# A change to a kernel

A Trainium2 kernel in Tile for eight cores. Each change is traced through the code before it is run; then its result is given, and at the end why.

## The inputs

From the reference program:

~~~python
D_MODEL = 1024
BATCH = 1
SEQ = 256
DEPTH = 1
HEAD_DIM = 64
N_MOBA_HEADS = 8
N_FOX_HEADS = 8
MOBA_WIDTH = N_MOBA_HEADS * HEAD_DIM
FOX_WIDTH = N_FOX_HEADS * HEAD_DIM
MOBA_BLOCK = 256
MOBA_TOPK = 3
Q_CHUNK = 128
ROPE_THETA = 500000.0
ROPE_DIM = HEAD_DIM // 4
D_FF = 11 * D_MODEL // 4
CONV_WIDTH = 3
NORM_EPS = 1e-6
N_BRANCH = 2
NEG_INF = -1e30
IN_SPLITS = (MOBA_WIDTH, MOBA_WIDTH, MOBA_WIDTH, FOX_WIDTH, FOX_WIDTH, FOX_WIDTH, N_FOX_HEADS, N_BRANCH * D_MODEL)
IN_COLS = sum(IN_SPLITS)
kernel_name = "hybrid_moba_fox_gated_convffn"
_drawn_inputs = setup_float32
def setup_float32(seed: int = 0) -> dict:
    key = jax.random.key(0)
    ks = jax.random.split(key, 18)
    f32 = jnp.float32
    def nrm(k, shape, scale):
        return jax.random.normal(k, shape, f32) * scale
    def gain(k, shape):
        return 1.0 + 0.02 * jax.random.normal(k, shape, f32)
    return {
        "x": nrm(ks[0], (BATCH, SEQ, D_MODEL), 1.0),
        "attn_norm_g": gain(ks[1], (DEPTH, D_MODEL)),
        "w_in": nrm(ks[2], (DEPTH, D_MODEL, IN_COLS), D_MODEL ** -0.5),
        "b_forget": nrm(ks[3], (DEPTH, N_FOX_HEADS), 0.1),
        "b_gate": nrm(ks[4], (DEPTH, N_BRANCH, D_MODEL), 0.1),
        "moba_q_norm_g": gain(ks[5], (DEPTH, HEAD_DIM)),
        "moba_k_norm_g": gain(ks[6], (DEPTH, HEAD_DIM)),
        "fox_q_norm_g": gain(ks[7], (DEPTH, HEAD_DIM)),
        "fox_k_norm_g": gain(ks[8], (DEPTH, HEAD_DIM)),
        "w_branch_moba": nrm(ks[9], (DEPTH, MOBA_WIDTH, D_MODEL), MOBA_WIDTH ** -0.5),
        "w_branch_fox": nrm(ks[10], (DEPTH, FOX_WIDTH, D_MODEL), FOX_WIDTH ** -0.5),
        "w_out": nrm(ks[11], (DEPTH, D_MODEL, D_MODEL), D_MODEL ** -0.5),
        "ffn_norm_g": gain(ks[12], (DEPTH, D_MODEL)),
        "w_ffn_up": nrm(ks[13], (DEPTH, D_MODEL, 2 * D_FF), D_MODEL ** -0.5),
        "ffn_conv_w": nrm(ks[14], (DEPTH, CONV_WIDTH, D_FF), CONV_WIDTH ** -0.5),
        "ffn_conv_b": nrm(ks[15], (DEPTH, D_FF), 0.02),
        "w_ffn_down": nrm(ks[16], (DEPTH, D_FF, D_MODEL), D_FF ** -0.5),
    }
def setup_float32(seed=0):
    import zlib
    import numpy as np
    out = dict(_drawn_inputs(seed))
    spreads = {}
    factors = {'attn_norm_g': 4.832,
     'b_forget': 3.153,
     'b_gate': 3.687,
     'moba_q_norm_g': 8.0,
     'moba_k_norm_g': 8.0,
     'fox_q_norm_g': 8.0,
     'fox_k_norm_g': 8.0,
     'ffn_norm_g': 4.056,
     'ffn_conv_b': 5.646}
    for name, (base, spread) in spreads.items():
        noise = np.random.default_rng([zlib.crc32(name.encode()), seed]).standard_normal(out[name].shape)
        drawn = base * np.exp(spread * noise) if base else spread * noise
        out[name] = __import__('jax').numpy.asarray(drawn.astype(out[name].dtype))
    for name, factor in factors.items():
        out[name] = (out[name] * factor).astype(out[name].dtype)
    return out
def setup_inputs():
    return {k: jnp.asarray(v).astype(jnp.bfloat16) for k, v in setup_float32(0).items()}
~~~

## The kernel

This version passes the check below. Lines that stand in the diff are not repeated here, as marked.

~~~python
import numpy as np
from concourse import mybir, bass
import concourse.tile as tile
GROUPS = [list(range(8))]
BF = mybir.dt.bfloat16
F16 = mybir.dt.float16
F32 = mybir.dt.float32
ALU = mybir.AluOpType
ACT = mybir.ActivationFunctionType
X = mybir.AxisListType.X
NEG = -1e30
# ... lines 12 to 18 stand in the diff
        "w_branch_moba": (None, None, c),
        "w_branch_fox": (None, None, c),
        "w_out": (None, None, c),
        "w_ffn_down": (None, None, c),
        "ffn_conv_w": (None, None, c),
        "ffn_conv_b": (None, c),
        "ffn_norm_g": (None, c),
        "b_gate": (None, None, c),
        "b_forget": (None, c),
    }
def kernel(tc, ins, outs):
    nc = tc.nc
    ds = bass.ds
    x = ins["x"][0]
    w_in = ins["w_in"][0]
    pos = np.arange(256, dtype=np.float64)
    inv = 500000.0 ** (-np.arange(8, dtype=np.float64) * 2.0 / 16.0)
    ang = pos[:, None] * inv[None, :]
    cs = np.concatenate([np.cos(ang), np.cos(ang), -np.sin(ang), np.sin(ang)], axis=1)
    rope_np = np.ascontiguousarray(cs.reshape(2, 128, 32).transpose(1, 0, 2)).astype(np.float32)
    rope_dram = nc.inline_tensor(rope_np, name="rope_tab")
# ... lines 40 to 46 stand in the diff
        def T(shape, dt, name):
            return sb.tile(shape, dt, name=name)
        def bank(dt=F32):
# ... lines 50 to 107 stand in the diff
        rope = T([128, 2, 32], F32, "rope")
# ... lines 109 to 301 stand in the diff
        SLOT = "R p f -> S p R f"
        with tc.collective(replica_groups=GROUPS, shared_outs=[b[:] for b in bufs], sems=len(bufs)) as cc:
            def gather(dst, src, pat, sizes=None):
# ... lines 305 to 343 stand in the diff
                for b in range(2):
                    for j in range(4):
# ... lines 346 to 433 stand in the diff
~~~

## The check

Each version is built for the chip and then run in the instruction-level simulator with its race detector on. The run must end, and the outputs must be finite and agree with the reference within bounds. A version can fail by a data race, a semaphore race, a deadlock, NaN or inf, wrong values, a read of memory that it has not written, or a refusal by the build. The simulator fills memory that was never written with NaN and refuses most reads of bytes that still belong to an earlier tile. Tile gives a tile its slot at its first write; tiles of one tag take their slots in the order in which the code first writes them, while other ready work may be reordered; a deadlock over slots is found when the kernel is built. The race detector takes semaphore waits and drains, with what follows from them, as order. Queue order serves between TensorE's matmuls and transposes, except in the row-tile case below; on another engine it does not order a compute instruction's write after an earlier compute instruction's read, whatever the distance. It also counts as data races, when nothing orders them, two engines on one PSUM bank and 32-partition quadrant, reads included; two matmuls from different row tiles of one tiling mode into one bank and quadrant; and two Pool instructions in which different Q7 cores both read or both write the same 16 partitions, the cores being counted from each operand's start partition. A wait on an engine's compute instruction covers its earlier compute instructions. Most reads of SBUF or PSUM bytes last written under another tensor's name are refused, padding included.

## Change 1, to the kernel above

~~~diff
--- before.py
+++ after.py
@@ -12,7 +12,6 @@
 EPS = 1e-6
 FW = 352
 CH = [(0, 128), (128, 128), (256, 96)]
-NQ = 417
 def input_shard_spec():
     c = ("core_a", "core_b", "hbm")
     return {
@@ -40,7 +39,7 @@
     with (
         tc.tile_pool(name="sb", bufs=1) as sb,
         tc.tile_pool(name="wk", bufs=2) as wk,
-        tc.tile_pool(name="ps", bufs=7, space=bass.MemoryType.PSUM) as ps,
+        tc.tile_pool(name="ps", bufs=6, space=bass.MemoryType.PSUM) as ps,
         tc.tile_pool(name="pw", bufs=1, space=bass.MemoryType.PSUM) as pw,
         tc.manual_schedule(),
     ):
@@ -50,58 +49,67 @@
             return ps.tile([128, 512 if dt == F32 else 1024], dt, tag="ps", name="ps")
         V, A, G, PE = nc.vector, nc.scalar, nc.gpsimd, nc.tensor
         ts, tt, stt = V.tensor_scalar, V.tensor_tensor, V.scalar_tensor_tensor
+        xt = T([128, 2, 1024], BF, "xt")
+        for t in range(2):
+            A.dma_start(out=xt[:, t, :], in_=x[t * 128:(t + 1) * 128, :])
+        A.preload_act_table_set("natural_log_exp_and_others")
         pid = nc.sync.partition_id()
-        xt = T([128, 2, 1024], BF, "xt")
-        for t in range(2):
-            nc.sync.dma_start(out=xt[:, t, :], in_=x[t * 128:(t + 1) * 128, :])
+        dma = nc.sync.dma_start
         w_in_k = w_in.rearrange("(k p) c -> p k c", p=128)
-        wqr = T([128, 8, 385], BF, "wqr")
+        wq = T([128, 8, 384], BF, "wq")
         for k in range(8):
-            nc.sync.dma_start(
-                out=wqr[:, k, 0:384].rearrange("p (j c) -> p j c", j=6),
-                in_=w_in[k * 128:(k + 1) * 128, 0:3072].rearrange("p (j c) -> p j c", j=6)[:, :, ds(pid * 64, 64)],
-            )
-            if k == 3:
-                nc.sync.dma_start(out=wqr[:, :, 384:385], in_=w_in_k[:, :, ds(pid + 3072, 1)])
+            dma(out=wq[:, k].rearrange("p (j c) -> p j c", j=6),
+                in_=w_in[k * 128:(k + 1) * 128, 0:3072].rearrange("p (j c) -> p j c", j=6)[:, :, ds(pid * 64, 64)])
+        wf = T([128, 8, 1], BF, "wf")
+        dma(out=wf[:], in_=w_in_k[:, :, ds(pid + 3072, 1)])
         wgr = T([128, 2, 8, 128], BF, "wgr")
         for b in range(2):
-            nc.sync.dma_start(out=wgr[:, b], in_=w_in_k[:, :, ds(pid * 128 + 3080 + 1024 * b, 128)])
+            dma(out=wgr[:, b], in_=w_in_k[:, :, ds(pid * 128 + 3080 + 1024 * b, 128)])
         wbr = T([128, 2, 4, 128], BF, "wbr")
         for b, nm in enumerate(("w_branch_moba", "w_branch_fox")):
-            nc.sync.dma_start(out=wbr[:, b], in_=ins[nm][0].rearrange("(p j) c -> p j c", j=4))
+            dma(out=wbr[:, b], in_=ins[nm][0].rearrange("(p j) c -> p j c", j=4))
         xs = T([128, 2, 128], BF, "xs")
-        nc.sync.dma_start(out=xs[:], in_=x.rearrange("(t p) d -> p t d", p=128)[:, :, ds(pid * 128, 128)])
+        dma(out=xs[:], in_=x.rearrange("(t p) d -> p t d", p=128)[:, :, ds(pid * 128, 128)])
         wo = T([128, 8, 128], BF, "wo")
-        nc.sync.dma_start(out=wo[:], in_=ins["w_out"][0].rearrange("(p k) c -> p k c", k=8))
+        dma(out=wo[:], in_=ins["w_out"][0].rearrange("(p k) c -> p k c", k=8))
         wup = T([128, 8, 2, FW], BF, "wup")
         w_up_k = ins["w_ffn_up"][0].rearrange("(k p) (b c) -> p k b c", p=128, b=2)
-        for k0 in range(0, 8, 2):
+        def load_up(k0, b):
+            dma(out=wup[:, k0:k0 + 2, b], in_=w_up_k[:, k0:k0 + 2, b, ds(pid * FW, FW)])
+        for k0 in (0, 2):
             for b in range(2):
-                nc.sync.dma_start(out=wup[:, k0:k0 + 2, b], in_=w_up_k[:, k0:k0 + 2, b, ds(pid * FW, FW)])
+                load_up(k0, b)
         wd = T([128, 3, 8, 128], BF, "wd")
-        w_dn = ins["w_ffn_down"][0].rearrange("(r f) c -> f r c", r=8)
-        for j, (o, n) in enumerate(CH):
-            nc.sync.dma_start(out=wd[0:n, j], in_=w_dn[o:o + n])
+        w_dn = ins["w_ffn_down"][0].rearrange("(r f) c -> r f c", r=8)
+        def load_down(j):
+            o, n = CH[j]
+            dma(out=wd[:, j, 0:n // 16], in_=w_dn[:, o:o + n].rearrange("r (e i) c -> r e (i c)", e=16))
+        def hold(*tiles):
+            for a in tiles:
+                V.memset(a, 0.0)
         junk = T([128, 512], BF, "junk")
         V.memset(junk[:], 0.0)
         pjunk = pw.tile([128, 512], F32, name="pjunk")
         def warm(n, w=512):
             for _ in range(n):
                 PE.matmul(pjunk[:, 0:w], lhsT=junk[:, 0:128], rhs=junk[:, 0:w], start=True, stop=True)
-        A.preload_act_table_set("natural_log_exp_and_others")
         oneb = T([128, 128], BF, "oneb")
         V.memset(oneb[:], 1.0)
         onef = T([128, 128], F32, "onef")
         V.memset(onef[:], 1.0)
         vpad = T([128, 2, 2, 128], BF, "vpad")
         V.memset(vpad[:], 0.0)
-        epst = T([128, 1], F32, "epst")
-        V.memset(epst[:], EPS)
+        epst = T([128, 3], F32, "epst")
+        V.memset(epst[:, 0:1], EPS)
+        V.memset(epst[:, 1:2], 64 * EPS)
+        V.memset(epst[:, 2:3], -0.5)
         s1 = T([8, 128], BF, "s1")
         G.dma_start(out=s1[:], in_=ins["attn_norm_g"][0].rearrange("(k p) -> k p", p=128))
+        idh = T([128, 128], F16, "idh")
+        G.memset(idh[:], 1.0)
+        G.affine_select(out=idh[:], in_=idh[:], pattern=[[-1, 128]], compare_op=ALU.is_equal, fill=0.0, base=0, channel_multiplier=1)
         idb = T([128, 128], BF, "idb")
-        G.memset(idb[:], 1.0)
-        G.affine_select(out=idb[:], in_=idb[:], pattern=[[-1, 128]], compare_op=ALU.is_equal, fill=0.0, base=0, channel_multiplier=1)
+        G.tensor_copy(out=idb[:], in_=idh[:])
         gains = T([128, 2, 2, 64], BF, "gains")
         for h, j, nm in ((0, 0, "moba_q_norm_g"), (0, 1, "moba_k_norm_g"), (1, 0, "fox_q_norm_g"), (1, 1, "fox_k_norm_g")):
             G.dma_start(out=gains[:, h, j, :], in_=ins[nm][0:1, :].to_broadcast([128, 64]))
@@ -109,193 +117,131 @@
         G.dma_start(out=rope[:], in_=rope_dram[:, :, :])
         bfg = T([128, 1], BF, "bfg")
         G.dma_start(out=bfg[:], in_=ins["b_forget"][0:1, :].to_broadcast([128, 1]))
-        idh = T([128, 128], F16, "idh")
-        G.tensor_copy(out=idh[:], in_=idb[:])
+        gtab = T([128, 2, 2, 2, 64], F32, "gtab")
+        stab = T([128, 2, 2, 16], F32, "stab")
+        for t in range(2):
+            G.tensor_copy(out=gtab[:, t, :, 0], in_=gains[:, :, 0])
+            G.tensor_scalar(out=gtab[:, t, :, 1], in0=gains[:, :, 1], scalar1=8.0, scalar2=None, op0=ALU.mult)
+            for u in range(2):
+                G.tensor_tensor(out=stab[:, t, :, u * 8:u * 8 + 8], in0=gtab[:, t, 0, :, 8 - u * 8:16 - u * 8],
+                                in1=rope[:, t, 16 + u * 8:24 + u * 8].unsqueeze(1).to_broadcast([128, 2, 8]), op=ALU.mult)
+            G.tensor_tensor(out=gtab[:, t, 0, :, 0:16], in0=gtab[:, t, 0, :, 0:16],
+                            in1=rope[:, t, 0:16].unsqueeze(1).to_broadcast([128, 2, 16]), op=ALU.mult)
+        bff = T([128, 2], F32, "bff")
+        G.tensor_scalar(out=bff[:, 0:1], in0=bfg[:], scalar1=1.0, scalar2=None, op0=ALU.mult)
+        G.tensor_scalar(out=bff[:, 1:2], in0=bfg[:], scalar1=-1.0, scalar2=None, op0=ALU.mult)
+        ut = T([128, 2, 128], BF, "ut")
+        G.memset(ut[:], 1.0)
+        G.affine_select(out=ut[:, 0], in_=ut[:, 0], pattern=[[1, 128]], compare_op=ALU.is_ge, fill=0.0, base=0, channel_multiplier=-1)
         msk = T([128, 256], BF, "msk")
         G.memset(msk[:], 0.0)
         G.affine_select(out=msk[:, 128:256], in_=msk[:, 128:256], pattern=[[-1, 128]], compare_op=ALU.is_ge, fill=NEG, base=0, channel_multiplier=1)
-        gtab = T([128, 2, 2, 2, 64], F32, "gtab")
-        stab = T([128, 2, 2, 16], F32, "stab")
-        for t in range(2):
-            V.tensor_copy(out=gtab[:, t, :, 0], in_=gains[:, :, 0])
-            ts(out=gtab[:, t, :, 1], in0=gains[:, :, 1], scalar1=8.0, scalar2=None, op0=ALU.mult)
-            for u in range(2):
-                tt(out=stab[:, t, :, u * 8:u * 8 + 8], in0=gtab[:, t, 0, :, 8 - u * 8:16 - u * 8],
-                   in1=rope[:, t, 16 + u * 8:24 + u * 8].unsqueeze(1).to_broadcast([128, 2, 8]), op=ALU.mult)
-            tt(out=gtab[:, t, 0, :, 0:16], in0=gtab[:, t, 0, :, 0:16],
-               in1=rope[:, t, 0:16].unsqueeze(1).to_broadcast([128, 2, 16]), op=ALU.mult)
-        warm(5)
-        xT = T([128, 8, 256], BF, "xT")
-        xsq = wk.tile([128, 1024], BF, tag="xsq", name="xsq")
-        ssx = T([128, 2], F32, "ssx")
-        s1p = bank(BF)
-        sT = T([128, 8], F32, "sT")
-        for t in range(2):
-            for q in range(2):
-                pt = bank(BF)
-                for k in range(4 * q, 4 * q + 4):
-                    PE.transpose(pt[:, (k - 4 * q) * 128:(k - 4 * q + 1) * 128], xt[:, t, k * 128:(k + 1) * 128], idb[:])
-                if t == 0 and q == 0:
-                    PE.transpose(s1p[:, 0:8], s1[:], idb[0:8, 0:8])
-                    V.tensor_copy(out=sT[:], in_=s1p[:, 0:8])
-                dst = xT[:, 4 * q:4 * q + 4, t * 128:(t + 1) * 128]
-                src = pt[:, 0:512].rearrange("p (k s) -> p k s", k=4)
-                if q:
-                    A.copy(out=dst, in_=src)
-                else:
-                    V.tensor_copy(out=dst, in_=src)
-        for t in range(2):
-            A.activation(out=xsq[:], in_=xt[:, t, :], func=ACT.Square, accum_out=ssx[:, t:t + 1])
-        wq = T([128, 8, NQ], F16, "wq")
-        pj = [bank() for _ in range(2)]
-        for k in range(8):
-            sk = sT[:, k:k + 1]
-            ts(out=wq[:, k, 0:385], in0=wqr[:, k], scalar1=sk, scalar2=None, op0=ALU.mult)
-            for u in range(2):
-                G.tensor_scalar(
-                    out=wq[:, k, 385:417].rearrange("p (j c) -> p j c", j=2)[:, :, u * 8:u * 8 + 8],
-                    in0=wqr[:, k, 0:128].rearrange("p (j c) -> p j c", j=2)[:, :, 8 - u * 8:16 - u * 8],
-                    scalar1=sk, scalar2=None, op0=ALU.mult)
-            for t in range(2):
-                PE.matmul(pj[t][:, 0:NQ], lhsT=xT[:, k, t * 128:(t + 1) * 128], rhs=wq[:, k], start=k == 0, stop=k == 7)
-        msx = T([128, 2], F32, "msx")
-        ts(out=msx[:], in0=ssx[:], scalar1=1.0 / 1024, scalar2=EPS, op0=ALU.mult, op1=ALU.add)
-        epq = T([128, 2], F32, "epq")
-        ts(out=epq[:], in0=msx[:], scalar1=64 * EPS, scalar2=None, op0=ALU.mult)
-        lnx = T([128, 2], F32, "lnx")
-        rs = T([128, 2], F32, "rs")
-        A.activation(out=lnx[:], in_=msx[:], func=ACT.Ln)
-        A.activation(out=rs[:], in_=lnx[:], func=ACT.Exp, scale=-0.5)
-        bff = T([128, 1], F32, "bff")
-        V.tensor_copy(out=bff[:], in_=bfg[:])
-        ut = T([128, 2, 128], BF, "ut")
-        G.memset(ut[:], 1.0)
-        G.affine_select(out=ut[:, 0], in_=ut[:, 0], pattern=[[1, 128]], compare_op=ALU.is_ge, fill=0.0, base=0, channel_multiplier=-1)
         s1b = T([3, 128], BF, "s1b")
         G.dma_start(out=s1b[0:2, :], in_=ins["b_gate"][0])
         G.dma_start(out=s1b[2:3, :], in_=ins["ffn_norm_g"][:, :])
         s2 = T([4, FW], BF, "s2")
         G.dma_start(out=s2[0:3, :], in_=ins["ffn_conv_w"][0])
         G.dma_start(out=s2[3:4, :], in_=ins["ffn_conv_b"][:, :])
+        warm(8)
+        hT = T([128, 8, 256], F16, "hT")
+        xsq = T([128, 1024], BF, "xsq")
+        ssx = T([128, 2], F32, "ssx")
+        lnx = T([128, 2], F32, "lnx")
+        rs = T([128, 2], F32, "rs")
+        xn = T([128, 2, 1024], F16, "xn")
+        sT = T([128, 8], F32, "sT")
+        s1p = bank(BF)
+        PE.transpose(s1p[:, 0:8], s1[:], idb[0:8, 0:8])
+        V.tensor_copy(out=sT[:], in_=s1p[:, 0:8])
+        KD = 5
+        for t in range(2):
+            A.activation(out=xsq[:], in_=xt[:, t, :], func=ACT.Square, accum_out=ssx[:, t:t + 1])
+            A.activation(out=lnx[:, t:t + 1], in_=ssx[:, t:t + 1], func=ACT.Ln, scale=1.0 / 1024, bias=epst[:, 0:1])
+            A.activation(out=rs[:, t:t + 1], in_=lnx[:, t:t + 1], func=ACT.Exp, scale=-0.5)
+        for t in range(2):
+            tk = slice(t * 128, (t + 1) * 128)
+            ts(out=xn[:, t], in0=xt[:, t], scalar1=rs[:, t:t + 1], scalar2=None, op0=ALU.mult)
+            pt = bank(F16)
+            for k in (5, 6, 7, 0, 1, 2, 3, 4):
+                PE.transpose(pt[:, k * 128:(k + 1) * 128], xn[:, t, k * 128:(k + 1) * 128], idh[:])
+            for k in range(KD, 8):
+                A.activation(out=hT[:, k, tk], in_=pt[:, k * 128:(k + 1) * 128], func=ACT.Copy, scale=sT[:, k:k + 1])
+            tt(out=hT[:, 0:KD, tk], in0=pt[:, 0:KD * 128].rearrange("p (k s) -> p k s", k=KD),
+               in1=sT[:, 0:KD].unsqueeze(2).to_broadcast([128, KD, 128]), op=ALU.mult)
+            if t == 0:
+                warm(2)
+        pj = [bank() for _ in range(2)]
+        def proj(t, k):
+            PE.matmul(pj[t][:, 0:384], lhsT=hT[:, k, t * 128:(t + 1) * 128], rhs=wq[:, k], start=k == 0, stop=k == 7)
+        for k in range(5):
+            proj(0, k)
+        for k in range(5):
+            proj(1, k)
+        for k in range(5, 8):
+            for t in range(2):
+                proj(t, k)
+        pf = bank()
+        for t in range(2):
+            for k in range(8):
+                PE.matmul(pf[:, t:t + 1], lhsT=hT[:, k, t * 128:(t + 1) * 128], rhs=wf[:, k], start=k == 0, stop=k == 7)
+        sb_ps = bank(BF)
+        PE.transpose(sb_ps[:, 0:3], s1b[:], idb[0:3, 0:3])
+        cw_ps = bank(BF)
+        for j, (o, n) in enumerate(CH):
+            PE.transpose(cw_ps[0:n, 4 * j:4 * j + 4], s2[:, o:o + n], idb[0:4, 0:4])
         p4 = [pj[t][:, 0:384].rearrange("p (h j c) -> p h j c", h=2, j=3) for t in range(2)]
-        ps2 = [pj[t][:, 385:417].rearrange("p (j c) -> p j c", j=2) for t in range(2)]
         ssq = T([128, 2, 4], F32, "ssq")
         lnq = T([128, 2, 4], F32, "lnq")
         rq = T([128, 2, 4], F32, "rq")
         qk = T([128, 2, 2, 2, 64], F16, "qk")
-        zb = T([128, 2], F32, "zb")
         qkT = T([128, 2, 256], F16, "qkT")
         sq = [T([128, 2, 2, 64], F32, f"sq{t}") for t in range(2)]
         qg = [T([128, 2, 2, 64], F32, f"qg{t}") for t in range(2)]
         rb = [T([128, 2, 16], F32, f"rb{t}") for t in range(2)]
-        for t in range(2):
-            A.activation(out=sq[t][:], in_=p4[t][:, :, 0:2, :], func=ACT.Square)
-        for t in range(2):
-            tt(out=qg[t][:], in0=p4[t][:, :, 0:2, :], in1=gtab[:, t], op=ALU.mult)
-            V.reduce_sum(out=ssq[:, t], in_=sq[t][:].rearrange("p h j c -> p (h j) c"), axis=X)
-            tt(out=rb[t][:], in0=ps2[t], in1=stab[:, t], op=ALU.mult)
-            tt(out=qg[t][:, 0, :, 0:16], in0=qg[t][:, 0, :, 0:16], in1=rb[t][:], op=ALU.add)
-            ts(out=zb[:, t:t + 1], in0=pj[t][:, 384:385], scalar1=rs[:, t:t + 1], scalar2=bff[:, 0:1], op0=ALU.mult, op1=ALU.add)
-            A.activation(out=lnq[:, t], in_=ssq[:, t], func=ACT.Ln, bias=epq[:, t:t + 1])
-            A.activation(out=rq[:, t], in_=lnq[:, t], func=ACT.Exp, scale=-0.5)
-        for t in range(2):
-            tt(out=qk[:, t].rearrange("p j h c -> p h j c"), in0=qg[t][:],
-               in1=rq[:, t].rearrange("p (h j) -> p h j", h=2).unsqueeze(3).to_broadcast([128, 2, 2, 64]), op=ALU.mult)
+        qraw = T([128, 2, 2, 64], F32, "qraw")
         az = T([128, 2], F32, "az")
         ez = T([128, 2], F32, "ez")
         lz = T([128, 2], F32, "lz")
-        A.activation(out=az[:], in_=zb[:], func=ACT.Abs)
+        nz = T([128, 2], F32, "nz")
+        sp = T([128, 2], F32, "sp")
+        sph = T([128, 2], BF, "sph")
+        spl = T([128, 2], BF, "spl")
+        def norm(t):
+            A.activation(out=lnq[:, t], in_=ssq[:, t], func=ACT.Ln, bias=epst[:, 1:2])
+            A.activation(out=rq[:, t], in_=lnq[:, t], func=ACT.Exp, scale=-0.5)
+        def gained(eng, t, src):
+            eng.tensor_tensor(out=qg[t][:], in0=src, in1=gtab[:, t], op=ALU.mult)
+            for u in range(2):
+                eng.tensor_tensor(out=rb[t][:, :, u * 8:u * 8 + 8], in0=src[:, 0, :, 8 - u * 8:16 - u * 8], in1=stab[:, t, :, u * 8:u * 8 + 8], op=ALU.mult)
+            eng.tensor_tensor(out=qg[t][:, 0, :, 0:16], in0=qg[t][:, 0, :, 0:16], in1=rb[t][:], op=ALU.add)
+        def normed(t):
+            tt(out=qk[:, t].rearrange("p j h c -> p h j c"), in0=qg[t][:],
+               in1=rq[:, t].rearrange("p (h j) -> p h j", h=2).unsqueeze(3).to_broadcast([128, 2, 2, 64]), op=ALU.mult)
+        for t in range(2):
+            A.activation(out=sq[t][:], in_=p4[t][:, :, 0:2, :], func=ACT.Square)
+        V.reduce_sum(out=ssq[:, 0], in_=sq[0][:].rearrange("p h j c -> p (h j) c"), axis=X)
+        norm(0)
+        A.copy(out=qraw[:], in_=p4[1][:, :, 0:2, :])
+        gained(V, 0, p4[0][:, :, 0:2, :])
+        normed(0)
+        gained(G, 1, qraw[:])
+        V.reduce_sum(out=ssq[:, 1], in_=sq[1][:].rearrange("p h j c -> p (h j) c"), axis=X)
+        norm(1)
+        normed(1)
+        A.activation(out=az[:], in_=pf[:, 0:2], func=ACT.Abs, bias=bff[:, 0:1])
         A.activation(out=ez[:], in_=az[:], func=ACT.Exp, scale=-1.0)
         A.activation(out=lz[:], in_=ez[:], func=ACT.Ln, bias=1.0)
-        nz = T([128, 2], F32, "nz")
-        G.tensor_scalar(out=nz[:], in0=zb[:], scalar1=-1.0, scalar2=0.0, op0=ALU.mult, op1=ALU.max)
-        sp = T([128, 2], F32, "sp")
+        A.activation(out=nz[:], in_=pf[:, 0:2], func=ACT.Relu, scale=-1.0, bias=bff[:, 1:2])
         G.tensor_tensor(out=sp[:], in0=nz[:], in1=lz[:], op=ALU.add)
-        sph = T([128, 2, 128], BF, "sph")
-        spl = T([128, 2, 128], BF, "spl")
-        spb = sp[:].unsqueeze(2).to_broadcast([128, 2, 128])
-        G.tensor_copy(out=sph[:], in_=spb)
-        G.tensor_tensor(out=spl[:], in0=spb, in1=sph[:], op=ALU.subtract)
-        S = [[bank() for _ in range(2)] for _ in range(2)]
-        qT, kT = qkT[:, 0], qkT[:, 1]
-        P = [[T([128, 128 * (q + 1)], BF, f"P{q}{h}") for h in range(2)] for q in range(2)]
-        PT = [[T([128, q + 1, 128], BF, f"PT{q}{h}") for h in range(2)] for q in range(2)]
-        nm = T([128, 4], F32, "nm")
-        sm = T([128, 4], F32, "sm")
-        rc = T([128, 4], F32, "rc")
-        oT = [T([128, 128], BF, f"oT{t}") for t in range(2)]
-        hp = [slice(0, 64), slice(64, 128)]
-        def qk_transpose(t):
-            p = bank(F16)
-            for j in range(2):
-                PE.transpose(p[:, j * 128:(j + 1) * 128], qk[:, t, j].rearrange("p h c -> p (h c)"), idh[:])
-            f = A.copy if t == 0 else V.tensor_copy
-            f(out=qkT[:, :, t * 128:(t + 1) * 128], in_=p[:, 0:256].rearrange("p (j s) -> p j s", j=2))
-        def scores(q):
-            for h in range(2):
-                PE.matmul(S[q][h][:, 0:q * 128 + 128], lhsT=idb[:], rhs=msk[:, 128 - 128 * q:256], start=True, stop=False)
-            for h in range(2):
-                PE.matmul(S[q][h][:, 0:128 * (q + 1)], lhsT=qT[hp[h], q * 128:q * 128 + 128], rhs=kT[hp[h], 0:128 * (q + 1)], start=False, stop=h == 0)
-            s_ = S[q][1]
-            for i, part in enumerate((sph, spl)):
-                PE.matmul(s_[:, 0:128 * (q + 1)], lhsT=part[:, 0], rhs=ut[:, 0:q + 1].rearrange("p a b -> p (a b)"), start=False, stop=q == 0 and i == 1)
-                if q == 1:
-                    PE.matmul(s_[:, 128:256], lhsT=part[:, 1], rhs=ut[:, 0], start=False, stop=i == 1)
-        def softmax(q):
-            w = 128 * (q + 1)
-            for h in range(2):
-                i = 2 * q + h
-                V.tensor_reduce(out=nm[:, i:i + 1], in_=S[q][h][:, 0:w], axis=X, op=ALU.max, negate=True)
-                A.activation(out=P[q][h][:], in_=S[q][h][:, 0:w], func=ACT.Exp, bias=nm[:, i:i + 1], accum_out=sm[:, i:i + 1])
-        def normalize(q):
-            for h in range(2):
-                i = 2 * q + h
-                V.reciprocal(out=rc[:, i:i + 1], in_=sm[:, i:i + 1])
-                ts(out=P[q][h][:], in0=P[q][h][:], scalar1=rc[:, i:i + 1], scalar2=None, op0=ALU.mult)
-        def p_transpose(q):
-            for h in range(2):
-                p = bank(BF)
-                for c in range(q + 1):
-                    PE.transpose(p[:, c * 128:(c + 1) * 128], P[q][h][:, c * 128:(c + 1) * 128], idb[:])
-                f = V.tensor_copy if h == 0 else A.copy
-                f(out=PT[q][h][:].rearrange("p a b -> p (a b)"), in_=p[:, 0:128 * (q + 1)])
-        def pv(q):
-            o = bank()
-            for h in range(2):
-                for c in range(q + 1):
-                    PE.matmul(o[:, 0:128], lhsT=vpad[:, c, h], rhs=PT[q][h][:, c], start=h == 0 and c == 0, stop=h == 1 and c == q)
-            V.tensor_copy(out=oT[q][:], in_=o[:, 0:128])
-        wg = T([128, 2, 8, 128], F16, "wg")
-        gp = [None, None]
-        def gate_mm(b, k0, k1):
-            if k0 == 0:
-                gp[b] = bank()
-            for k in range(k0, k1):
-                PE.matmul(gp[b][:, 0:256], lhsT=wg[:, b, k], rhs=xT[:, k], start=k == 0, stop=k == 7)
-        qk_transpose(0)
-        for t in range(2):
-            A.activation(out=vpad[:, t].rearrange("p h (e b j) -> p h e b j", e=16, b=2)[:, 0, :, 0, :],
-                         in_=p4[t][:, 0, 2, :].rearrange("p (e j) -> p e j", e=16), func=ACT.Copy, scale=rs[:, t:t + 1])
-            A.activation(out=vpad[:, t].rearrange("p h (e b j) -> p h e b j", e=16, b=2)[:, 1, :, 1, :],
-                         in_=p4[t][:, 1, 2, :].rearrange("p (e j) -> p e j", e=16), func=ACT.Copy, scale=rs[:, t:t + 1])
-        scores(0)
-        qk_transpose(1)
-        softmax(0)
-        scores(1)
-        normalize(0)
-        softmax(1)
-        p_transpose(0)
-        pv(0)
-        normalize(1)
-        p_transpose(1)
-        pv(1)
+        G.tensor_copy(out=sph[:], in_=sp[:])
+        G.tensor_tensor(out=spl[:], in0=sp[:], in1=sph[:], op=ALU.subtract)
         def split(dt, shape, name):
             return [T(shape, dt, f"{name}{t}") for t in range(2)]
         oall = split(BF, [128, 8, 128], "oall")
         mall = split(BF, [128, 8, 128], "mall")
         xall = split(BF, [128, 8, 128], "xall")
         sall = split(BF, [8, 128], "sall")
-        aall = [[T([n, 8, 128], BF, f"aall{t}{j}") for j, (_, n) in enumerate(CH)] for t in range(2)]
+        aall = [[T([128, n // 16, 128], BF, f"aall{t}{j}") for j, (_, n) in enumerate(CH)] for t in range(2)]
         fall = split(BF, [128, 8, 128], "fall")
         bufs = [*oall, *mall, *xall, *sall, *aall[0], *aall[1], *fall]
         PERM = "R (e i) c -> S (R e) i c"
@@ -305,39 +251,108 @@
                 s = cc.sems[[b is dst for b in bufs].index(True)]
                 inc = cc.remote_dma_broadcast_einops(dst[:], src, remote_sem=s, repeat=pat, sizes=sizes)
                 cc.wait_inc(s, inc, acquire=[dst[:]])
-            for t in range(2):
-                gather(oall[t], oT[t][:], PERM, {"e": 16})
+            S0 = bank()
+            S1 = bank()
+            S = [S0[:, 0:256].rearrange("p (h s) -> p h s", h=2), S1[:].rearrange("p (h s) -> p h s", h=2)]
+            qT, kT = qkT[:, 0], qkT[:, 1]
+            P = [T([128, 2, 128 * (q + 1)], BF, f"P{q}") for q in range(2)]
+            PT = [T([128, 2, q + 1, 128], BF, f"PT{q}") for q in range(2)]
+            nm = T([128, 4], F32, "nm")
+            sm = T([128, 4], F32, "sm")
+            rc = T([128, 4], F32, "rc")
+            oT = split(BF, [128, 128], "oT")
+            hp = [slice(0, 64), slice(64, 128)]
+            pg = pw.tile([128, 2, 256], F32, name="pg")
+            sTb = T([128, 3], F32, "sTb")
+            hb = T([128, 2], F32, "hb")
+            cw = T([128, 3, 4], F32, "cw")
+            dconv = T([128, 3, 3, 128], BF, "dconv")
+            def gate_mm(b):
+                for k in range(8):
+                    PE.matmul(pg[:, b], lhsT=wgr[:, b, k], rhs=hT[:, k], start=k == 0, stop=k == 7)
+            def qk_transpose(t):
+                p = bank(F16)
+                for j in range(2):
+                    PE.transpose(p[:, j * 128:(j + 1) * 128], qk[:, t, j].rearrange("p h c -> p (h c)"), idh[:])
+                f = A.copy if t == 0 else V.tensor_copy
+                f(out=qkT[:, :, t * 128:(t + 1) * 128], in_=p[:, 0:256].rearrange("p (j s) -> p j s", j=2))
+            def scores(q, h):
+                w = 128 * (q + 1)
+                s_ = S[q][:, h]
+                PE.matmul(s_, lhsT=idb[:], rhs=msk[:, 256 - w:256], start=True, stop=False)
+                PE.matmul(s_, lhsT=qT[hp[h], q * 128:q * 128 + 128], rhs=kT[hp[h], 0:w], start=False, stop=h == 0)
+                if h == 1:
+                    for i, part in enumerate((sph, spl)):
+                        PE.matmul(s_, lhsT=part[:, 0:1].to_broadcast([128, 128]), rhs=ut[:, 0:q + 1].rearrange("p a b -> p (a b)"), start=False, stop=q == 0 and i == 1)
+                        if q == 1:
+                            PE.matmul(s_[:, 128:256], lhsT=part[:, 1:2].to_broadcast([128, 128]), rhs=ut[:, 0], start=False, stop=i == 1)
+            def rowmax(q, h):
+                i = 2 * q + h
+                V.tensor_reduce(out=nm[:, i:i + 1], in_=S[q][:, h], axis=X, op=ALU.max, negate=True)
+                A.activation(out=P[q][:, h], in_=S[q][:, h], func=ACT.Exp, bias=nm[:, i:i + 1], accum_out=sm[:, i:i + 1])
+            def normalize(q, h):
+                i = 2 * q + h
+                V.reciprocal(out=rc[:, i:i + 1], in_=sm[:, i:i + 1])
+                ts(out=P[q][:, h], in0=P[q][:, h], scalar1=rc[:, i:i + 1], scalar2=0.5, op0=ALU.mult, op1=ALU.mult)
+            def p_transpose(q, h):
+                p = bank(BF)
+                for c in range(q + 1):
+                    PE.transpose(p[:, c * 128:(c + 1) * 128], P[q][:, h, c * 128:(c + 1) * 128], idb[:])
+                f = V.tensor_copy if h == 0 else A.copy
+                f(out=PT[q][:, h].rearrange("p a b -> p (a b)"), in_=p[:, 0:128 * (q + 1)])
+            def pv(q):
+                o = bank()
+                for h in range(2):
+                    for c in range(q + 1):
+                        PE.matmul(o[:, 0:128], lhsT=vpad[:, c, h], rhs=PT[q][:, h, c], start=h == 0 and c == 0, stop=h == 1 and c == q)
+                V.tensor_copy(out=oT[q][:], in_=o[:, 0:128])
+            qk_transpose(0)
+            scores(0, 0)
+            scores(0, 1)
+            def place_v(t):
+                for h in range(2):
+                    A.copy(out=vpad[:, t].rearrange("p h (e b j) -> p h e b j", e=16, b=2)[:, h, :, h, :],
+                           in_=p4[t][:, h, 2, :].rearrange("p (e j) -> p e j", e=16))
+            place_v(0)
+            rowmax(0, 0)
+            qk_transpose(1)
+            rowmax(0, 1)
+            scores(1, 0)
+            scores(1, 1)
+            normalize(0, 0)
+            rowmax(1, 0)
+            normalize(0, 1)
+            p_transpose(0, 0)
+            rowmax(1, 1)
+            p_transpose(0, 1)
+            place_v(1)
+            gate_mm(0)
+            pv(0)
+            gather(oall[0], oT[0][:], PERM, {"e": 16})
+            normalize(1, 0)
+            normalize(1, 1)
+            A.copy(out=cw[:].rearrange("p j c -> p (j c)"), in_=cw_ps[:, 0:12])
+            A.copy(out=sTb[:], in_=sb_ps[:, 0:3])
+            A.activation(out=hb[:], in_=sb_ps[:, 0:2], func=ACT.Copy, scale=0.5)
+            hold(wup[0:1, 4, 0, 0:1])
+            load_up(4, 0)
+            p_transpose(1, 0)
+            p_transpose(1, 1)
+            gate_mm(1)
+            pv(1)
+            gather(oall[1], oT[1][:], PERM, {"e": 16})
+            hold(wup[0:1, 4, 1, 0:1])
+            load_up(4, 1)
+            for j, (o, n) in enumerate(CH):
+                for c in range(3):
+                    G.tensor_scalar(out=dconv[0:n, j, c], in0=idb[0:n], scalar1=cw[0:n, j, c:c + 1], scalar2=None, op0=ALU.mult)
+            gs = [T([128, 258], BF, f"gs{j}") for j in range(3)]
+            for j in range(3):
+                G.memset(gs[j][:, 0:2], 0.0)
+            A.preload_act_table_set("silu_and_others")
+            gt = T([128, 2, 256], F32, "gt")
             for b in range(2):
-                for k in range(8):
-                    ts(out=wg[:, b, k], in0=wgr[:, b, k], scalar1=sT[:, k:k + 1], scalar2=None, op0=ALU.mult)
-            rsb_ps = bank()
-            for t in range(2):
-                dg = wk.tile([128, 128], F32, tag="dg", name="dg")
-                ts(out=dg[:], in0=idb[:], scalar1=rs[:, t:t + 1], scalar2=None, op0=ALU.mult)
-                PE.matmul(rsb_ps[:, t * 128:(t + 1) * 128], lhsT=onef[:], rhs=dg[:], start=True, stop=True)
-            rsb = T([128, 256], F32, "rsb")
-            V.tensor_copy(out=rsb[:], in_=rsb_ps[:, 0:256])
-            sb_ps = bank(BF)
-            PE.transpose(sb_ps[:, 0:3], s1b[:], idb[0:3, 0:3])
-            sTb = T([128, 3], F32, "sTb")
-            V.tensor_copy(out=sTb[:], in_=sb_ps[:, 0:3])
-            hb = T([128, 2], F32, "hb")
-            ts(out=hb[:], in0=sTb[:, 0:2], scalar1=0.5, scalar2=None, op0=ALU.mult)
-            gate = T([128, 2, 256], F32, "gate")
-            A.preload_act_table_set("silu_and_others")
-            for b in range(2):
-                gate_mm(b, 0, 8)
-                gz = wk.tile([128, 256], F32, tag="gz", name="gz")
-                tt(out=gz[:], in0=gp[b][:, 0:256], in1=rsb[:], op=ALU.mult)
-                gt = wk.tile([128, 256], F32, tag="gt", name="gt")
-                A.activation(out=gt[:], in_=gz[:], func=ACT.Tanh, scale=0.5, bias=hb[:, b:b + 1])
-                ts(out=gate[:, b], in0=gt[:], scalar1=0.5, scalar2=0.5, op0=ALU.mult, op1=ALU.add)
-            A.preload_act_table_set("natural_log_exp_and_others")
-            cw_ps = bank(BF)
-            cw = T([128, 3, 4], F32, "cw")
-            for j, (o, n) in enumerate(CH):
-                PE.transpose(cw_ps[0:n, 4 * j:4 * j + 4], s2[:, o:o + n], idb[0:4, 0:4])
-                V.tensor_copy(out=cw[0:n, j], in_=cw_ps[0:n, 4 * j:4 * j + 4])
+                A.activation(out=gt[:, b], in_=pg[:, b], func=ACT.Tanh, scale=0.5, bias=hb[:, b:b + 1])
             mT = split(BF, [128, 128], "mT")
             for t in range(2):
                 br = bank()
@@ -346,88 +361,105 @@
                         PE.matmul(br[:, b * 128:(b + 1) * 128], lhsT=wbr[:, b, j], rhs=oall[t][:, b * 4 + j], start=j == 0, stop=j == 3)
                 tk = slice(t * 128, (t + 1) * 128)
                 m2 = wk.tile([128, 2, 128], F32, tag="m2", name="m2")
-                tt(out=m2[:], in0=br[:, 0:256].rearrange("p (b s) -> p b s", b=2), in1=gate[:, :, tk], op=ALU.mult)
+                stt(out=m2[:], in0=gt[:, :, tk], scalar=1.0, in1=br[:, 0:256].rearrange("p (b s) -> p b s", b=2), op0=ALU.add, op1=ALU.mult)
                 tt(out=mT[t][:], in0=m2[:, 0], in1=m2[:, 1], op=ALU.add)
                 gather(mall[t], mT[t][:], PERM, {"e": 16})
-            x1T = split(BF, [128, 128], "x1T")
-            for t in range(2):
-                x1p = bank()
-                PE.matmul(x1p[:, 0:128], lhsT=xs[:, t], rhs=idb[:], start=True, stop=False)
+                if t == 0:
+                    hold(wup[0:1, 6, 0, 0:1], wup[0:1, 6, 1, 0:1])
+                    load_up(6, 0)
+                    load_up(6, 1)
+            x1 = split(F32, [128, 128], "x1")
+            va = T([128, 2], F32, "va")
+            vr = T([128, 2], F32, "vr")
+            rp = [None, None]
+            def out_proj(t):
+                p = bank()
+                PE.matmul(p[:, 0:128], lhsT=xs[:, t], rhs=idb[:], start=True, stop=False)
                 for k in range(8):
-                    PE.matmul(x1p[:, 0:128], lhsT=wo[:, k], rhs=mall[t][:, k], start=False, stop=k == 7)
+                    PE.matmul(p[:, 0:128], lhsT=wo[:, k], rhs=mall[t][:, k], start=False, stop=k == 7)
                 xg = wk.tile([128, 128], BF, tag="xg", name="xg")
-                ts(out=xg[:], in0=x1p[:, 0:128], scalar1=sTb[:, 2:3], scalar2=None, op0=ALU.mult)
+                ts(out=xg[:], in0=p[:, 0:128], scalar1=sTb[:, 2:3], scalar2=None, op0=ALU.mult)
                 gather(xall[t], xg[:], SLOT)
                 sqx = wk.tile([128, 128], BF, tag="sqx", name="sqx")
-                A.activation(out=sqx[:], in_=x1p[:, 0:128], func=ACT.Square)
-                V.tensor_copy(out=x1T[t][:], in_=x1p[:, 0:128])
-                sp_ = bank()
-                PE.matmul(sp_[0:1, 0:128], lhsT=oneb[:, 0:1], rhs=sqx[:], start=True, stop=True)
+                A.activation(out=sqx[:], in_=p[:, 0:128], func=ACT.Square)
+                r = bank()
+                PE.matmul(r[0:1, 0:128], lhsT=oneb[:, 0:1], rhs=sqx[:], start=True, stop=True)
                 sr = wk.tile([1, 128], BF, tag="sr", name="sr")
-                V.tensor_copy(out=sr[:], in_=sp_[0:1, 0:128])
+                V.tensor_copy(out=sr[:], in_=r[0:1, 0:128])
                 gather(sall[t], sr[:], "R p c -> S (R p) c", {"p": 1})
-            rs2 = split(F32, [128, 128], "rs2")
-            gs = [T([128, 258], F32, f"gs{j}") for j in range(3)]
-            for j in range(3):
-                G.memset(gs[j][:, 0:2], 0.0)
-            fo = [None, None]
-            aT = [[T([128, 128], BF, f"aT{t}{j}") for j in range(3)] for t in range(2)]
-            def up(t, j, b):
-                o, n = CH[j]
-                p = bank()
                 for k in range(8):
-                    PE.matmul(p[0:n, 0:128], lhsT=wup[:, k, b, o:o + n], rhs=xall[t][:, k], start=k == 0, stop=k == 7)
-                return p
-            def act(t, j, gps, ups):
-                n = CH[j][1]
-                lo = t * 128
-                tt(out=gs[j][0:n, 2 + lo:130 + lo], in0=gps[0:n, 0:128], in1=rs2[t][0:n], op=ALU.mult)
-                c2 = wk.tile([128, 128], F32, tag="c2", name="c2")
-                A.activation(out=c2[0:n], in_=gs[j][0:n, 2 + lo:130 + lo], func=ACT.Identity, scale=cw[0:n, j, 2:3], bias=cw[0:n, j, 3:4])
-                us = wk.tile([128, 128], F32, tag="us", name="us")
-                tt(out=us[0:n], in0=ups[0:n, 0:128], in1=rs2[t][0:n], op=ALU.mult)
-                c1 = wk.tile([128, 128], F32, tag="c1", name="c1")
-                stt(out=c1[0:n], in0=gs[j][0:n, 1 + lo:129 + lo], scalar=cw[0:n, j, 1:2], in1=c2[0:n], op0=ALU.mult, op1=ALU.add)
-                c0 = wk.tile([128, 128], F32, tag="c0", name="c0")
-                stt(out=c0[0:n], in0=gs[j][0:n, lo:128 + lo], scalar=cw[0:n, j, 0:1], in1=c1[0:n], op0=ALU.mult, op1=ALU.add)
-                sl = wk.tile([128, 128], F32, tag="sl", name="sl")
-                A.activation(out=sl[0:n], in_=c0[0:n], func=ACT.Silu)
-                tt(out=aT[t][j][0:n], in0=us[0:n], in1=sl[0:n], op=ALU.mult)
-                gather(aall[t][j], aT[t][j][0:n], SLOT)
+                    PE.matmul(r[:, 256:384], lhsT=mall[t][:, k], rhs=wo[:, k], start=k == 0, stop=k == 7)
+                tt(out=x1[t][:], in0=r[:, 256:384], in1=xs[:, t], op=ALU.add)
             def rms2(t):
                 p = bank()
-                PE.matmul(p[:, 0:128], lhsT=oneb[0:8, :], rhs=sall[t][:], start=True, stop=True)
-                ln2 = wk.tile([128, 128], F32, tag="ln2", name="ln2")
-                A.activation(out=ln2[:], in_=p[:, 0:128], func=ACT.Ln, scale=1.0 / 1024, bias=epst[:, 0:1])
-                A.activation(out=rs2[t][:], in_=ln2[:], func=ACT.Exp, scale=-0.5)
+                rp[t] = p
+                PE.matmul(p[:, 128:129], lhsT=sall[t][:], rhs=oneb[0:8, 0:1], start=True, stop=True)
+                ts(out=va[:, t:t + 1], in0=p[:, 128:129], scalar1=1.0 / 1024, scalar2=EPS, op0=ALU.mult, op1=ALU.add)
+                G.tensor_tensor(out=vr[:, t:t + 1], in0=va[:, t:t + 1], in1=epst[:, 2:3], op=ALU.pow)
+                dg = wk.tile([128, 128], F32, tag="dg", name="dg")
+                ts(out=dg[:], in0=idb[:], scalar1=vr[:, t:t + 1], scalar2=None, op0=ALU.mult)
+                return dg
+            def rms2_row(t, dg):
+                PE.matmul(rp[t][:, 0:128], lhsT=onef[:], rhs=dg[:], start=True, stop=True)
+                rr = wk.tile([128, 128], F32, tag="rr", name="rr")
+                A.copy(out=rr[:], in_=rp[t][:, 0:128])
+                rp[t] = rr
+            aT = [[T([128, 128], BF, f"aT{t}{j}") for j in range(3)] for t in range(2)]
+            gp, up_, cp = [None, None], [None, None], [None, None]
+            def up(t, j, b, dst):
+                o, n = CH[j]
+                for k in range(8):
+                    PE.matmul(dst[t][0:n, j * 128:(j + 1) * 128], lhsT=wup[:, k, b, o:o + n], rhs=xall[t][:, k], start=k == 0, stop=k == 7)
+            def gs_(t, j):
+                n = CH[j][1]
+                tt(out=gs[j][0:n, 2 + t * 128:130 + t * 128], in0=gp[t][0:n, j * 128:(j + 1) * 128], in1=rp[t][0:n], op=ALU.mult)
+            def conv(t, j):
+                n = CH[j][1]
+                for c in range(3):
+                    PE.matmul(cp[t][0:n, j * 128:(j + 1) * 128], lhsT=dconv[0:n, j, c, 0:n], rhs=gs[j][0:n, t * 128 + c:t * 128 + c + 128], start=c == 0, stop=c == 2)
+            def act(t, j):
+                n = CH[j][1]
+                js = slice(j * 128, (j + 1) * 128)
+                sl = wk.tile([128, 128], F32, tag="sl", name="sl")
+                A.activation(out=sl[0:n], in_=cp[t][0:n, js], func=ACT.Silu, bias=cw[0:n, j, 3:4])
+                tt(out=aT[t][j][0:n], in0=up_[t][0:n, js], in1=sl[0:n], op=ALU.mult)
+                gather(aall[t][j], aT[t][j][0:n], PERM, {"e": 16})
             def down(t, j):
                 if j == 0:
                     fo[t] = bank()
-                    PE.matmul(fo[t][:, 0:128], lhsT=x1T[t][:], rhs=idb[:], start=True, stop=False)
-                n = CH[j][1]
-                for r in range(8):
-                    PE.matmul(fo[t][:, 0:128], lhsT=aall[t][j][:, r], rhs=wd[0:n, j, r], start=False, stop=j == 2 and r == 7)
-            g00 = up(0, 0, 1)
-            rms2(0)
-            u00 = up(0, 0, 0)
-            g10 = up(1, 0, 1)
-            rms2(1)
-            A.preload_act_table_set("silu_and_others")
-            act(0, 0, g00, u00)
-            u10 = up(1, 0, 0)
-            act(1, 0, g10, u10)
-            for j in (1, 2):
-                for t in range(2):
-                    g_ = up(t, j, 1)
-                    u_ = up(t, j, 0)
-                    act(t, j, g_, u_)
-                    if j == 2:
-                        down(t, 0)
-                        down(t, 1)
+                ni = CH[j][1] // 16
+                for i in range(ni):
+                    PE.matmul(fo[t][:, 0:128], lhsT=aall[t][j][:, i], rhs=wd[:, j, i], start=j == 0 and i == 0, stop=j == 2 and i == ni - 1)
+            fo = [None, None]
+            out_proj(0)
+            dg0 = rms2(0)
+            out_proj(1)
+            hold(wd[0:1, 0, 0, 0:1], wd[0:1, 1, 0, 0:1], wd[0:1, 2, 0, 0:1])
+            for j in range(3):
+                load_down(j)
             for t in range(2):
-                down(t, 2)
+                gp[t] = bank()
+                up(t, 0, 1, gp)
+                rms2_row(t, dg0 if t == 0 else dg1)
+                up_[t] = bank()
+                up(t, 0, 0, up_)
+                gs_(t, 0)
+                cp[t] = bank()
+                conv(t, 0)
+                act(t, 0)
+                if t == 0:
+                    dg1 = rms2(1)
+                for j in (1, 2):
+                    up(t, j, 1, gp)
+                    gs_(t, j)
+                    up(t, j, 0, up_)
+                    conv(t, j)
+                    act(t, j)
+            for t in range(2):
+                for j in range(3):
+                    down(t, j)
                 fin = wk.tile([128, 128], BF, tag="fin", name="fin")
-                V.tensor_copy(out=fin[:], in_=fo[t][:, 0:128])
+                stt(out=fin[:], in0=fo[t][:, 0:128], scalar=vr[:, t:t + 1], in1=x1[t][:], op0=ALU.mult, op1=ALU.add)
                 gather(fall[t], fin[:], SLOT)
         for t in range(2):
-            nc.sync.dma_start(out=outs[0][0][t * 128:(t + 1) * 128, :], in_=fall[t][:].rearrange("p r c -> p (r c)"))
+            dma(out=outs[0][0][t * 128:(t + 1) * 128, :], in_=fall[t][:].rearrange("p r c -> p (r c)"))
~~~

### Trace

1. Hunks, in order.
- `NQ` is removed, and `ps` goes from 7 to 6 bufs.
- Loads: `xt` moves to the ACT queue. `wqr` becomes `wq` (384 columns) plus `wf`. `wup` loads are split, with later parts behind `hold`. `wd` is re-laid as `[128, j, i, c]`. `epst` gets 3 columns. `idh` and `idb` swap their making.
- Front part: `gtab`, `stab`, `bff`, `ut` move to Pool. `xn` is normalised before transposing, `hT` replaces `xT`, and `pf` holds the forget logits. `sb_ps` and `cw_ps` are written early. q/k norm is rebuilt.
- Attention: both heads of `S` share a bank, there is a new bank `pg`, P is scaled by 0.5, and `A.copy` fills `cw` and `sTb`.
- Output part: the gate is folded into `stt`; `x1` is token-major; rstd comes through Pool `pow`; the convolution runs on PE through `dconv`; `down` uses the PERM layout.

2. PSUM space. `pw` holds `pjunk` and `pg` (2×256×4 = 2048 bytes), one bank each. With 6 `ps` banks this makes 8 of 8. It closes on space.

3. Slots of `ps`, in first-write order: `s1p`, pt0, pt1, pj0, pj1, `pf`, then `sb_ps`, `cw_ps`, the `qk_transpose(0)` tile, S0, and so on. When `sb_ps` is written, the six slots have been used once, and `s1p`, pt0 and pt1 already have their last readers in the code above (`V.tensor_copy(out=sT...)`, the `hT` writes). At S0 the live tiles are pj0, pj1, `sb_ps` and `cw_ps`; `pf` was last read for `nz`. At S1, `place_v(0)` has retired pj0. In the last phase `gp`, `up_`, `cp` and one `rp` make four. Could a tile wait on a reader behind its own writer? None is found.

4. q/k arithmetic. `hT` is now normalised, so the epsilon is constant: `lnq` uses bias `epst[:, 1:2]` = 64·EPS on a sum of 64 squares, giving rstd/8, and k's gain carries the 8. `stab` reads `gtab` before the cosine multiply. It closes.

5. Forget path. `pf[:, t:t+1]` has two groups in one bank; group 0 ends at k = 7 before group 1 starts, and `start` clears bits, not data. `nz` = relu(−z − b) and `az` = |z + b| give softplus(−z − b). The Pool ops read `sp`, `nz`, `lz` in SBUF only. It closes.

6. Shared S bank. `scores(0, 0)` ends with a K = 64 matmul from partitions 0–63, and `scores(0, 1)` has one from 64–127 into the same bank and quadrants. Are two row tiles unordered here? Between them stands `PE.matmul(s_, lhsT=idb[:], ...start=True...)` with K = 128, which uses every row group and the same bank. Queue order holds on both sides of it, so the pair is ordered through it. Its `start` clears bits of head 0's columns, but that group is complete. This probably closes.

7. `rowmax` puts VectorE and ScalarE reads on one bank. The waits come from Tile's same-bank tracking between engines. Elementwise PSUM operands: `m2`, `x1`, `aT`, `fin` and `gs_` each have one PSUM input on VectorE, which the Trainium skill's PSUM page allows (at most one). All Pool operands are SBUF.

8. `load_down`: out `[128, ni, 128]`, in `[8, 16, ni*128]`. The element counts agree (8·16·1024 = 128·8·128). In flat order, partition 16r+e holds rows o + e·ni + i, which is the PERM layout of `aall`. The shapes of the two sides differ; the Trainium skill's DMA page speaks of both sides' slowest dims as separate, so differing dims are not ruled out. Some risk of a refusal remains.

9. `hold` memsets one element, then the load covers it; the matmuls read after the load. It closes. `wd[:, 2, 6:8]` is unwritten and unread, since `ni` = 6 for j = 2.

10. The `cw` path. The writers are `PE.transpose(cw_ps[0:n, 4 * j:4 * j + 4], s2[:, o:o + n], idb[0:4, 0:4])` over `CH`:
- j = 0: n = 128, columns 0–3, partitions 0–127.
- j = 1: n = 128, columns 4–7, partitions 0–127.
- j = 2: n = 96, columns 8–11, partitions 0–95.

The only reader is `A.copy(out=cw[:].rearrange("p j c -> p (j c)"), in_=cw_ps[:, 0:12])`, over all 128 partitions and 12 columns. So partitions 96–127, columns 8–11 are read without any write under `cw_ps`: 32 × 4 bf16 values.

11. Does another line write those bytes? `cw_ps` is a fresh `bank(BF)`, and no memset names it. The removed code read `cw_ps[0:n, 4 * j:4 * j + 4]` into `cw[0:n, j]`, which stayed within 96. `cw_ps` is the eighth `ps` tile on six slots, so its slot was used before: those bytes belong to an earlier tile (had pt's slot been given, the 16-bit transposes filled all 2 KiB of it). Does the matmul's has-written effect on unused partitions help? The PSUM page says that the bits, not the data, are affected there. So the read meets bytes of an earlier tile, or unwritten ones, on any slot choice.

12. Does it matter that the values go unused? `dconv[0:n, j, c]` and `bias=cw[0:n, j, 3:4]` use only n rows, so results would be right; the check still refuses the read itself.

13. Remaining places. `sb_ps[:, 0:3]` is fully written by one transpose (128 partitions). `gs[j][:, 0:2]` is zeroed and columns 2 onward are written for 0:n before `conv` reads 0:n; for t = 1, columns 128–129 come from t = 0. `dg1` is set at the end of the t = 0 trip before use. The final `stt` applies `vr` per token; `aT` uses raw up values, which is linear in that scale. `epst[:, 2:3]` = −0.5 feeds `pow` with fp32 SBUF operands on Pool; the Trainium skill does not say whether Pool takes `pow`.

14. Weighing. The unwritten read in step 10 happens on every schedule, at the `cw` copy in the attention phase. It comes ahead of the possible faults of the later phases, and the build refusals in steps 8 and 13 are only possible. The forecast is that the simulator refuses the read of `cw_ps[96:128, 8:12]`.

Verdict before the run: it reads memory that it has not written, or goes out of bounds (chance of passing: 6 in 100).

### Result

The version failed with a data race.

~~~text
concourse.bass_interp.WorkerRaceCondition: Worker process crashed during simulation: 1 (exit code 1), 2 (exit code 1), 3 (exit code 1), 4 (exit code 1), 5 (exit code 1), 6 (exit code 1), 7 (exit code 1), 8 (exit code 1)
Worker 1 raised bass_rust.PsumBankConflict: PSUM bank conflict (core 0): PE WRITE(ps_358) and the earlier PE WRITE(ps_358) both use PSUM bank 3, partitions 0-31, and nothing orders them: the earlier instruction is PE instruction #134 and engine PE is only synchronized with PE instructions through #130. PSUM collision: two Tensor Engine matmuls from different row tiles (stationary operands at SBUF partitions 0 and 64, tiling mode 64x128) write the same PSUM bank quadrant (partitions 0-127 and 0-127) without ordering. The PE array runs different row tiles of one tiling mode concurrently; on trn2 [cut]
Prior Instruction I-379 :  PE Matmult out=[dt.float32@ps_358_set:[[512, 128], [1, 128]]] in=[dt.float16@qkT_298_set+256:[[512, 64], [1, 128]], dt.float16@qkT_298_set:[[512, 64], [1, 128]]] start_tensor_calc=False stop_tensor_calc=True tile_size=(64, 128) tile_position=(0, 0) ldweights=False  layer=timed_kernel
Current Instruction I-381 :  PE Matmult out=[dt.float32@ps_358_set+128:[[512, 128], [1, 128]]] in=[dt.float16@qkT_298_set+33024:[[512, 64], [1, 128]], dt.float16@qkT_298_set+32768:[[512, 64], [1, 128]]] start_tensor_calc=False stop_tensor_calc=False tile_size=(64, 128) tile_position=(64, 0) ldweights=False  layer=timed_kernel
Prior Instruction Traceback:
File "kernel.py", line 310, in kernel
scores(0, 0)
File "kernel.py", line 283, in scores
PE.matmul(s_, lhsT=qT[hp[h], q * 128:q * 128 + 128], rhs=kT[hp[h], 0:w], start=False, stop=h == 0)
~~~

## Trying a fix

The message names two PE writes into `ps_358` (bank 3), I-379 and I-381. I-379 is the K=64 matmul ending `scores(0, 0)`, at tile position (0, 0). I-381, at column 128, reads `qkT` from partition 64, tile (64, 0): the one in `scores(0, 1)`. PE is ordered only through #130, before #134; the text is cut afterwards. The K=128 mask matmul between them gives no order, contrary to step 6. The line `S = [S0[:, 0:256]...` set it off by packing both heads per query; S1 repeats it. Giving each head a bank (128 + 256 = 384 columns) leaves one 64-row tile in each and keeps two banks. Step 10 shows another fault: the `cw` copy reads `cw_ps` partitions 96-127, columns 8-11, unwritten; that read is narrowed too.

~~~diff
--- before.py
+++ after.py
@@ -254,5 +254,5 @@
             S0 = bank()
             S1 = bank()
-            S = [S0[:, 0:256].rearrange("p (h s) -> p h s", h=2), S1[:].rearrange("p (h s) -> p h s", h=2)]
+            S = [[b[:, 0:128] for b in (S0, S1)], [b[:, 128:384] for b in (S0, S1)]]
             qT, kT = qkT[:, 0], qkT[:, 1]
             P = [T([128, 2, 128 * (q + 1)], BF, f"P{q}") for q in range(2)]
@@ -279,5 +279,5 @@
             def scores(q, h):
                 w = 128 * (q + 1)
-                s_ = S[q][:, h]
+                s_ = S[q][h]
                 PE.matmul(s_, lhsT=idb[:], rhs=msk[:, 256 - w:256], start=True, stop=False)
                 PE.matmul(s_, lhsT=qT[hp[h], q * 128:q * 128 + 128], rhs=kT[hp[h], 0:w], start=False, stop=h == 0)
@@ -289,6 +289,6 @@
             def rowmax(q, h):
                 i = 2 * q + h
-                V.tensor_reduce(out=nm[:, i:i + 1], in_=S[q][:, h], axis=X, op=ALU.max, negate=True)
-                A.activation(out=P[q][:, h], in_=S[q][:, h], func=ACT.Exp, bias=nm[:, i:i + 1], accum_out=sm[:, i:i + 1])
+                V.tensor_reduce(out=nm[:, i:i + 1], in_=S[q][h], axis=X, op=ALU.max, negate=True)
+                A.activation(out=P[q][:, h], in_=S[q][h], func=ACT.Exp, bias=nm[:, i:i + 1], accum_out=sm[:, i:i + 1])
             def normalize(q, h):
                 i = 2 * q + h
@@ -332,5 +332,6 @@
             normalize(1, 0)
             normalize(1, 1)
-            A.copy(out=cw[:].rearrange("p j c -> p (j c)"), in_=cw_ps[:, 0:12])
+            A.copy(out=cw[:, 0:2].rearrange("p j c -> p (j c)"), in_=cw_ps[:, 0:8])
+            A.copy(out=cw[0:96, 2], in_=cw_ps[0:96, 8:12])
             A.copy(out=sTb[:], in_=sb_ps[:, 0:3])
             A.activation(out=hb[:], in_=sb_ps[:, 0:2], func=ACT.Copy, scale=0.5)
~~~

Each score bank now sees one 64-row tile only, and head 0's finished columns survive the later `start`. S1 is first written earlier, at `scores(0, 1)`: pj0, pj1, `sb_ps`, `cw_ps` and S0 are live, so it takes the sixth slot, freed by the `qkT` copy. `qk_transpose(1)` then takes pj0's slot after `place_v(0)`. No slot cycle appears. Every used `cw` row is still filled. Faults in the unrun later phases remain the main risk. Chance of passing: 77 in 100.

The patched version passed the check.

The run confirms that the patched version passes in the simulator; it was not run on a chip. The patch cures the row-tile conflict and keeps two score banks. It gives up an overlap: `scores(1, h)` now writes the bank that `rowmax(0, h)` reads, so it waits for those reads. The narrowed `cw` copy was not run alone, so the pass does not prove that hunk was needed.

## Why change 1 failed

The deciding rule comes from the stated check and the message: row tiles of one tiling mode may run at once, and queue order does not order their writes to one bank and quadrant. The rule is per bank and quadrant, so disjoint columns do not help, and a matmul issued between the two is no wait.

The earlier passing kernel was protected by `S = [[bank() for _ in range(2)] for _ in range(2)]`, which gave each head its own bank.

The PSUM page measures error 1004 for such pairs at 4 or more columns. Whether a full-height matmul between them would prevent it on a chip is unclear here.

The trace in hindsight. Step 6 went wrong. It found the exact pair, then closed it with "Queue order holds on both sides of it, so the pair is ordered through it". That was assumed; no rule printed says so, and the check excepts row tiles from queue order. Step 14 then dropped the place altogether, although step 6 had closed only with "probably".

The fault of steps 10 and 11 stands in the code of the failing version. That refusal was not run, and it comes later in the program than `scores(0, 1)`, so ranking it first was wrong. The patched version does not have it: it copies columns 8–11 from `cw_ps[0:96, 8:12]` alone. The build refusals feared in steps 8 and 13 did not come.

Two small statements of the trace are also false, without bearing on the result. Step 1 lists `ut` among what moves to Pool, but the removed lines already made it with `G.memset` and `G.affine_select`. Step 13 puts `dg1` at the end of the t = 0 trip, but `dg1 = rms2(1)` stands after `act(t, 0)`, before the loop over j = 1 and 2; it is still set before its use.

To carry over. When a change puts the outputs of matmuls from different row tiles of one tiling mode (here 64-row stationary operands that start at partitions 0 and 64) into one PSUM bank and quadrant, look for a wait between them, or give each row tile its own bank; disjoint columns, or a full-height matmul in the queue between them, did not satisfy the detector.
